# A change to a kernel

A Trainium2 kernel in raw Bass. Each change is traced through the code before it is run; then its result is given, and at the end why.

## The inputs

From the reference program:

~~~python
D_MODEL = 1024
BATCH = 1
SEQ = 512
DEPTH = 2
DEC_BATCH = 8
DEC_SEQ = 16
PAST_LEN = 256
CHUNK = 64
CONV_W = 4
EPS = 1e-6
SSD_HEADS = 16
SSD_HEAD_DIM = 64
SSD_INNER = SSD_HEADS * SSD_HEAD_DIM
SSD_GROUPS = 2
SSD_STATE = 64
SSD_CONV_DIM = SSD_INNER + 2 * SSD_GROUPS * SSD_STATE
LRU_WIDTH = 1024
LRU_BLOCKS = 16
LRU_BLOCK_DIM = LRU_WIDTH // LRU_BLOCKS
LRU_C = 8.0
PEER_HEADS = 8
PEER_KEYS = 128
PEER_EXPERTS = PEER_KEYS * PEER_KEYS
PEER_KEY_DIM = 256
PEER_TOPK = 16
PEER_BLOCK = 128
Z_END = SSD_INNER
XBC_END = Z_END + SSD_CONV_DIM
DT_END = XBC_END + SSD_HEADS
LX_END = DT_END + LRU_WIDTH
LY_END = LX_END + LRU_WIDTH
GS_END = LY_END + D_MODEL
IN_COLS = GS_END + D_MODEL
kernel_name = 'hybrid_ssd_rglru_peer_stream_step'
~~~

The reference program's inputs, by name, type and shape:

~~~text
x_prompt: float32 [1, 512, 1024]
x_sample: float32 [8, 16, 1024]
c_prompt: float32 [1, 1024]
c_sample: float32 [8, 1024]
state_ssd: float32 [2, 8, 16, 64, 64]
state_ssd_conv: float32 [2, 8, 3, 1280]
state_lru: float32 [2, 8, 1024]
state_lru_conv: float32 [2, 8, 3, 1024]
ln1_w: float32 [2, 1024]
ln2_w: float32 [2, 1024]
w_mod: float32 [2, 1024, 6144]
b_mod: float32 [2, 6144]
w_in: float32 [2, 1024, 6416]
ssd_conv_w: float32 [2, 4, 1280]
ssd_conv_b: float32 [2, 1280]
ssd_dt_bias: float32 [2, 16]
ssd_a_log: float32 [2, 16]
ssd_d: float32 [2, 16]
ssd_norm_w: float32 [2, 1024]
lru_conv_w: float32 [2, 4, 1024]
lru_conv_b: float32 [2, 1024]
lru_wa: float32 [2, 16, 64, 64]
lru_ba: float32 [2, 1024]
lru_wx: float32 [2, 16, 64, 64]
lru_bx: float32 [2, 1024]
lru_lambda: float32 [2, 1024]
w_br_ssd: float32 [2, 1024, 1024]
w_br_lru: float32 [2, 1024, 1024]
w_out: float32 [2, 1024, 1024]
peer_wq: float32 [2, 1024, 2048]
peer_k1: float32 [2, 128, 128]
peer_k2: float32 [2, 128, 128]
peer_u: float32 [2, 16384, 1024]
peer_v: float32 [2, 16384, 1024]
final_norm_w: float32 [1024]
~~~

## The kernel

This version passes the check below. Parts that the changes do not touch are left out, as marked.

~~~python
import concourse.bass as bass
from concourse import mybir
from contextlib import ExitStack
F32 = mybir.dt.float32
U32 = mybir.dt.uint32
ALU = mybir.AluOpType
ACT = mybir.ActivationFunctionType
AX = mybir.AxisListType
DEPTH, D, P = 2, 1024, 128
KT = D // P
H = P // 2
SEQ, STREAMS, SLEN = 512, 8, 16
TT = SEQ + STREAMS * SLEN
NT = TT // P
HEADS, HD, NS = 16, 64, 64
CONVC = D + 4 * NS
W = 4
HIST = W - 1
# ... lines 19 to 26 left out
Z0, X0, DT0, LX0, LY0, GS0, GL0 = 0, D, D + CONVC, D + CONVC + HEADS, 2 * D + CONVC + HEADS, 3 * D + CONVC + HEADS, \
    4 * D + CONVC + HEADS
NEG = -3.0e38
# ... lines 30 to 36 stand in the diff
OPENS = [LAYER.index(l) for l in range(DEPTH)]
ENDS = [OPENS[l] + len(GROUPS[l]) - 1 for l in range(DEPTH)]
STARTS = {LAYER[r] * NT + FIRST[r]: r for r in range(REGIONS)}
KEPT = {s: i for l in range(DEPTH) for i, s in enumerate(s for s in range(l * NT, l * NT + NT) if s not in STARTS)}
# ... lines 41 to 45 left out
N1_SQ = (0, 0, 1, 1, 2, 2, 3, 3)
N2_SQ = (2, 3, 4, 5, 6, 7, 8, 9)
# ... lines 48 to 54 stand in the diff
    b["OUT"] = b["M"] + 33
    b["Q"] = b["OUT"] + 18
    b["END"] = b["Q"] + 22
    return b
BASE = [bases(r) for r in range(REGIONS)]
# ... lines 60 to 66 stand in the diff
    return SHARE[max((BASE[r][name], name) for name in SHARE if BASE[r][name] <= i)[1]]
TAKE_OUT, TURN_OUT, ADD = (2, 3), (3, 5), (4, 6)
TURN_H, COPY_H = ((5, 6), (8, 11)), ((6, 7), (9, 12))
def around(s, p):
# ... lines 71 to 74 left out
    past = BLOCKS * s + block - 1 if i >= BLOCKS * (passes(s) - 1) and BLOCKS * s + block else None
    if s == 0 and i == BLOCKS:
# ... lines 77 to 83 stand in the diff
    fresh = [(0, p) for p in range(PAIRS)]
    for i in range(LENGTH[0]):
# ... lines 86 to 141 left out
    return sum(1 for u in range(s + 1) if same_group(u))
# ... lines 143 to 148 left out
def segment(s, u):
    i, place = divmod(u, length(s))
    h, block = divmod(i, BLOCKS)
# ... lines 152 to 161 stand in the diff
    ctx = ExitStack()
    with ctx:
        def sb(name, shape, dt=F32):
            return ctx.enter_context(nc.sbuf_tensor(name, shape, dt))
        def sem(name):
            return ctx.enter_context(nc.semaphore(name))
# ... lines 168 to 175 stand in the diff
        U = {n: sem("setup_" + n) for n in ("c", "exp", "ax", "vectors")}
        projected = sem("projected")
        S = {n: sem(n) for n in PER}
        E = {n: sem("peer_" + n) for n in ("ready", "spread", "dots", "gelu", "wgt", "diag", "used", "osb", "h_turned", "h_rows",
                                           "o_turned", "o_read", "exp_in", "exp_out")}
        F = {n: sem("final_" + n) for n in ("sq", "sum", "mean", "root", "y", "turned", "copied")}
        stepped = sem("dve_step")
        def at(name, n, i=0):
            return n * PER[name] + i + 1
# ... lines 185 to 206 left out
        blend = sb("blend", [P, P])
# ... lines 208 to 210 left out
        modE = sb("modE", [P, DEPTH, 6 * KT, 9])
# ... lines 212 to 215 left out
        after = [sb(f"after{s}", [P, P]) for s in range(2)]
# ... lines 217 to 221 left out
        tails = sb("tails", [P, 18, 27])
# ... lines 223 to 231 left out
        lruN = sb("lruN", [P, KT, 9])
        first8 = sb("first8", [P, 8])
        RM = 10624
        region = sb("region", [P, RM])
# ... lines 236 to 238 left out
        def room(lo, *shape):
            n = 1
            for s in shape:
                n *= s
            assert lo + n <= RM, (lo, n)
            v = region[:, lo:lo + n]
            if len(shape) == 2:
                return v.rearrange("p (a b) -> p a b", a=shape[0])
            if len(shape) == 3:
                return v.rearrange("p (a b c) -> p a b c", a=shape[0], b=shape[1])
            return v
        def b16(ap, n=SLEN):
            return ap.unsqueeze(len(ap.shape)).to_broadcast([*ap.shape, n])
# ... lines 252 to 258 left out
        def by_stream(v):
            return v.rearrange("p (b t) -> p b t", t=SLEN)
        class Layout:
            def __init__(self, r):
# ... lines 263 to 267 left out
                self.xbc = room(0, 10, N)
                self.gates = room(8 * N, 2, N)
                self.lx = room(10 * N, KT, N)
                self.mixed = room(18 * N, KT, N)
                self.m1 = room(26 * N, N)
                self.sq4 = room(0, 4, N)
                self.rs = room(4 * N, N)
                at = 10 * N
# ... lines 276 to 290 stand in the diff
                z = 18 * N
                self.zth, self.zsq, self.zt, self.zrs = room(z, 2, N), room(z + 2 * N, 2, N), room(z + 4 * N, N), room(z + 5 * N, N)
                self.lpad = room(24 * N, 2, self.pad + 1)
                self.lacc = room(24 * N + 2 * (self.pad + 1), self.pad + 1)
                self.lru = [room(18 * N + i * N, N) for i in range(8)]
                self.rec = room(26 * N, N)
                self.qT = room(10 * N, 2, 2, N)
            def streams(self, v):
                return v[:, HIST + self.PN:self.pad].rearrange("p (b t) -> p b t", b=STREAMS)
# ... lines 300 to 304 left out
        with nc.Block() as block:
            @block.sync
            def _(sp):
                n = 0
                def load(src, size=D):
                    nonlocal n
                    if n >= SLOTS:
                        sp.wait_ge(projected, n - SLOTS + 1)
                    sp.dma_start(wslot[:, n % SLOTS, 0:size], src).then_inc(wready[n % SLOTS], 16)
# ... lines 314 to 316 left out
                def mod_chunk(c):
                    if c >= 4:
                        sp.wait_ge(S["mod_main"], c - 3)
                    sp.dma_start(mod_slab[:, c % 4, :], a["w_modt"].rearrange("l c p k -> p (l c) k")[:, c, :]).then_inc(mod_in[c % 4], 16)
                sp.dma_start(xT[:], a["x_t"].rearrange("p (k t) -> p k t", k=KT)).then_inc(loaded["x"], 16)
                sp.dma_start(cin, a["c_t"].rearrange("p (k s) -> p k s", k=KT)).then_inc(loaded["c"], 16)
                sp.dma_start(vec[:], a["vectors"].rearrange("p (l c) -> p l c", l=DEPTH)).then_inc(loaded["vec"], 16)
                for c in range(4):
                    mod_chunk(c)
                def small_ones(l):
                    if l:
                        sp.wait_ge(S["dt_mm"], OPENS[l])
                        sp.wait_ge(S["xfill"], at("xfill", OPENS[l] - 1, 17))
                        sp.wait_ge(S["scores"], at("scores", OPENS[l] - 1, 7))
                    sp.dma_start(wdt[:], a["w_dt"].rearrange("p (l c) -> p l c", l=DEPTH)[:, l, :]).then_inc(loaded["wdt"], 16)
                    sp.dma_start(histT[:], a["histories"].rearrange("p (l j c) -> p l j c", l=DEPTH, j=18)[:, l, :, :]).then_inc(loaded["hist"], 16)
                    sp.dma_start(kT[:], a["keys"].rearrange("p (l i k) -> p l i k", l=DEPTH, i=2)[:, l, :, :]).then_inc(loaded["keys"], 16)
# ... lines 334 to 347 stand in the diff
                    if r == OPENS[l]:
                        small_ones(l)
# ... lines 350 to 426 left out
            def _(pe):
# ... lines 428 to 519 left out
                def ssd_tile(r, u, i):
# ... lines 521 to 541 left out
                    if i in (2, 3):
                        for q in (2 * i - 4, 2 * i - 3):
                            pe.wait_ge(*((S["ea"], at("ea", tt, q)) if i == 2 else (S["e"], at("e", tt, q - 2))))
                            pe.matmul(bank(5 + q % 2), after[s][:], heads4(q), start=True, stop=True).then_inc(S["seg"], 1)
                    if i in (4, 5):
                        q = i - 4
                        pe.wait_ge(S["w"], at("w", tt, q))
                        if q == 0:
                            pe.wait_ge(S["xdt"], at("xdt", tt))
# ... lines 551 to 557 left out
                        if not s:
                            rows = slice(64 * q, 64 * q + 64)
# ... lines 560 to 565 left out
                    if i == 5 and not s:
                        pe.wait_ge(S["xw"], at("xw", tt))
                        pe.wait_ge(S["btok"], at("btok", tt))
                        pe.wait_ge(S["e"], at("e", tt, 2))
                        for q in range(2):
                            last = pe.matmul(bank(5)[64 * q:64 * q + 64, :], lay.btok[:, q * NS:(q + 1) * NS],
                                             lay.xw[:, 8 * q:8 * q + 8, :].rearrange("p h c -> p (h c)"), start=True, stop=True)
                        last.then_inc(S["stadd"], 1)
# ... lines 574 to 590 stand in the diff
                        pe.wait_ge(S["dtax"], l + 1)
                        for j in range(8):
# ... lines 593 to 609 stand in the diff
                        last.then_inc(S["stout"], 1)
                def ssd_stage(r, i):
                    for u in range(COUNT[r]):
                        ssd_tile(r, u, i - 6 * u)
                def z_stage(r, i):
                    lay = G[r]
                    l = lay.l
                    if 0 <= i < 8:
# ... lines 618 to 621 left out
                        else:
                            pe.wait_ge(S["ys"], at("ys", l * 4 + lay.t + lay.nt - 1, i))
# ... lines 624 to 630 left out
                def lx_stage(r, i):
                    lay = G[r]
                    if 0 <= i < 8:
                        if i < 2:
                            pe.wait_ge(S["zg"], at("zg", r, 6 + i))
                        else:
                            pe.wait_ge(S["xfill"], at("xfill", r, 10 + i - 2))
# ... lines 638 to 841 left out
            def _(act):
                def norm(n, i, squares, mean):
# ... lines 844 to 858 left out
                    if mean + 3 <= i < mean + 7:
                        for k in (2 * (i - mean - 3), 2 * (i - mean - 3) + 1):
# ... lines 861 to 865 left out
                            act.activation(v, v, ACT.Identity, scale=modE[:, l, scale * KT + k, 0:1],
                                           bias=modE[:, l, shift * KT + k, 0:1]).then_inc(S["modulated"], 1)
                def modulation(c):
# ... lines 869 to 871 left out
                    if c == 12:
                        act.wait_ge(S["state"], at("state", 0, COUNT[0]))
                    act.activation(mod_row, bank(5), ACT.Copy).then_inc(S["mod_row"], 1)
                def fill(r, j, xpad):
# ... lines 876 to 879 left out
                    act.wait_ge(projected, POS[r, "X" if j < 10 else "LX"] + (j if j < 10 else j - 10) + 1)
                    if j % 10 >= 2 or j in (10, 11):
                        act.wait_ge(S["conved"], at("conved", r, j - 2))
                    if not lay.first:
                        act.activation(x[:, 0:HIST], carry[:, j, :], ACT.Copy)
# ... lines 885 to 893 stand in the diff
                        if i == 1 and lay.first:
                            act.wait_ge(S["zeroed"], at("zeroed", lay.l, 0))
                        elif i == 1 and lay.sample:
                            act.wait_ge(loaded["hist"], 16 * (lay.l + 1))
                        fill(r, i - 1, lay.xpad)
                    if 2 <= i < 12:
                        j = i - 2
                        act.wait_ge(S["conved"], at("conved", r, j))
                        if j >= 2:
# ... lines 903 to 910 stand in the diff
                        act.wait_ge(S["dt_ax"], r + 1)
                        n = lay.nt * HEADS
                        act.activation(spw[:, 0, 0:n], spw[:, 0, 0:n], ACT.Exp).then_inc(S["dt_ex"], 1)
                def ssd_tile(r, u, i):
# ... lines 915 to 918 left out
                    if i == 1:
                        act.wait_ge(S["front"], tt + 1)
                        if tt:
                            act.wait_ge(S["xw"], tt)
                            act.wait_ge(S["state"], at("state", l, t))
                        act.activation(ex[:], bank(7)[:, 0:48], ACT.Exp).then_inc(S["ex"], 1)
                    if i == 2:
                        for hh in range(2):
# ... lines 927 to 929 left out
                            act.activation(lay.ea[:, 4 * hh:4 * hh + 4, :].rearrange("p h q -> p (h q)"), bank(5 + hh), ACT.Exp)\
                               .then_inc(S["ea"], 1)
# ... lines 932 to 936 left out
                    if s:
                        dst = a["new_ssd_sample"].rearrange("l b (i hh) p n -> (hh p) l i b n", hh=2)
                        if i == 8:
                            act.wait_ge(S["dec"], l + 1)
# ... lines 941 to 947 stand in the diff
                            out = a["new_ssd_prompt"].rearrange("l o (q j hh) p n -> (hh p) (l o) q j n", q=2, hh=2)
# ... lines 949 to 959 stand in the diff
                def z_stage(r, i):
                    lay = G[r]
                    if 1 <= i < 9:
                        j = i - 1
                        act.wait_ge(projected, POS[r, "Z"] + j + 1)
                        if j >= 2:
                            act.wait_ge(S["zg"], at("zg", r, j - 2))
                        act.activation(lay.zth[:, j % 2, :], bank(3 + j % 2)[:, 0:lay.N], ACT.Tanh, scale=0.5).then_inc(S["zth"], 1)
                    if 2 <= i < 10:
# ... lines 969 to 972 left out
                        act.activation(lay.zsq[:, j % 2, :], lay.xbc[:, j, :], ACT.Square).then_inc(S["zsq"], 1)
# ... lines 974 to 976 left out
                def lx_stage(r, i):
                    lay = G[r]
# ... lines 979 to 984 stand in the diff
                def lru_stage(r, i):
# ... lines 986 to 992 left out
                    if 1 <= i < 9:
                        k = i - 1
                        R, I, Gl = (lay.lru[2 * n + k % 2] for n in (0, 1, 3))
                        if k >= 2:
                            act.wait_ge(S["lr_fin"], at("lr_fin", r, k - 2))
# ... lines 998 to 1000 left out
                        act.wait_ge(projected, POS[r, "LRU"] + 2 * k + 2)
                        act.activation(R, bank(5)[:, 0:lay.N], ACT.Tanh, scale=0.5, bias=vec[:, l, BA + k:BA + k + 1]).then_inc(S["gates_read"], 1)
                        act.activation(I, bank(6)[:, 0:lay.N], ACT.Tanh, scale=0.5, bias=vec[:, l, BX + k:BX + k + 1]).then_inc(S["gates_read"], 1)
                        act.wait_ge(S["gates_read"], at("gates_read", r, 2 * k))
                        act.activation(R, R, ACT.Tanh, scale=lamH[:, l, k:k + 1], bias=lamH[:, l, k:k + 1]).then_inc(S["lr_t"], 1)
                        act.activation(Gl, bank(3 + k % 2)[:, 0:lay.N], ACT.Gelu_apprx_tanh).then_inc(S["lr_g"], 1)
                def merge_stage(r, i):
                    lay = G[r]
                    l = lay.l
                    if 1 <= i < 33 and i % 2:
                        j, q = divmod(i - 1, 4)
                        q //= 2
                        act.wait_ge(projected, POS[r, "M"] + 4 * j + 2 * q + 1)
# ... lines 1014 to 1017 left out
                        act.activation(lay.gates[:, q, :], bank(3 + 2 * q)[:, 0:lay.N], ACT.Tanh, scale=0.5).then_inc(S["mg"], 1)
                    if lay.sample and 3 <= i < 17 and i % 2:
# ... lines 1020 to 1028 stand in the diff
                            name, lo, hi = (("conv", 0, 4), ("conv", 4, 8), ("conv", 8, 10), ("lconv", 0, 4), ("lconv", 4, 8))[n]
                            new_p, new_s = a["new_ssd_conv_prompt" if name == "conv" else "new_lru_conv_prompt"], \
                                a["new_ssd_conv_sample" if name == "conv" else "new_lru_conv_sample"]
                            w = (hi - lo) * P
                            act.dma_start(new_p.rearrange("l b w c -> (l b w) c")[l * 3:l * 3 + 3, lo * P:hi * P], rows[0:3, 0:w]).then_inc(written, 16)
                            act.dma_start(new_s.rearrange("l b w c -> (l b w) c")[l * 24:l * 24 + 24, lo * P:hi * P], rows[3:27, 0:w]).then_inc(written, 16)
                        else:
                            c = slice((n - 5) * 512, (n - 4) * 512)
                            act.dma_start(a["new_lru_prompt"].rearrange("l b c -> (l b) c")[l:l + 1, c], rows[0:1, :]).then_inc(written, 16)
                            act.dma_start(a["new_lru_sample"].rearrange("l b c -> (l b) c")[l * 8:l * 8 + 8, c], rows[1:9, :]).then_inc(written, 16)
                def q_stage(r, i):
                    lay = G[r]
                    l, s = lay.l, lay.l * NT + lay.t
                    if i == 1 and r == 0:
                        act.wait_ge(S["qturn"], 1)
                        for half in range(2):
                            act.activation(hrow[:, 0, half * 512:(half + 1) * 512], bank(5 + half), ACT.Copy).then_inc(E["h_rows"], 1)
                    if 1 <= i < 17:
                        n = i - 1
                        j, q = divmod(n, 2)
                        act.wait_ge(projected, POS[r, "Q"] + n + 1)
                        if j >= 2:
                            act.wait_ge(S["scores"], at("scores", r, j - 2))
                        act.activation(lay.qT[:, j % 2, q, :], bank(3 + q)[:, 0:lay.N], ACT.Copy).then_inc(S["q_taken"], 1)
# ... lines 1053 to 1061 left out
                def final(t, i):
# ... lines 1063 to 1076 left out
                    if i == 7:
                        act.wait_ge(F["copied"], 2 * t + 2)
                        dst = a["y_prompt"].rearrange("o (t p) d -> p (o t) d", p=P)[:, t, :] if t < 4 else a["y_sample"].rearrange("b t d -> (b t) d")
# ... lines 1080 to 1149 left out
                act.activation(negA[:], vec[:, :, ALOG:ALOG + HEADS], ACT.Exp).then_inc(U["exp"], 1)
# ... lines 1151 to 1158 left out
                for e, steps in PLAN:
                    for r, i in steps[:1]:
                        mix(r, i)
                    if e:
                        pair(*e)
# ... lines 1164 to 1171 stand in the diff
                def st(ins):
                    nonlocal steps_done
                    ins.then_inc(stepped, 1)
                    steps_done += 1
# ... lines 1176 to 1199 left out
                def norm(n, i, mean):
# ... lines 1201 to 1213 left out
                    if i == mean + 6 and lay.sample:
# ... lines 1215 to 1219 left out
                        dve.tensor_tensor(v, v, b16(modE[:, l, shift * KT:(shift + 1) * KT, 1:9]), ALU.add).then_inc(S["sampled"], 1)
                def modulation(c):
# ... lines 1222 to 1227 left out
                    if i in (3, 9):
                        v = modE[:, l, 4 * i - 4:4 * i + 4, :]
                        ln = LN1 if i == 3 else LN2
                        dve.scalar_tensor_tensor(v, v, 1.0, b16(vec[:, l, ln:ln + KT], 9), ALU.add, ALU.mult).then_inc(S["modset"], 1)
# ... lines 1232 to 1235 left out
                def convolve(r, j, xpad, acc):
# ... lines 1237 to 1240 left out
                    jj = j if j < 10 else j - 10
                    dve.wait_ge(S["xfill"], at("xfill", r, j))
                    if 2 <= j < 10:
                        dve.wait_ge(S["xth"], at("xth", r, j - 2))
# ... lines 1245 to 1247 left out
                    if j == 10 and lay.sample:
                        dve.wait_ge(S["sadd"], at("sadd", l, 7))
# ... lines 1250 to 1256 stand in the diff
                    w = lambda k: vec[:, l, wcol + k * n + jj:wcol + k * n + jj + 1]
                    st(dve.tensor_scalar(y, x[:, 0:NY], w(0), vec[:, l, bcol + jj:bcol + jj + 1], ALU.mult, ALU.add))
# ... lines 1259 to 1261 left out
                        settle()
                    if j < 10:
# ... lines 1264 to 1271 stand in the diff
                def x_stage(r, i):
                    lay = G[r]
                    l = lay.l
                    n = lay.nt * HEADS
                    v = dt[:, 0:lay.nt, :].rearrange("p t h -> p (t h)")
                    if i == 0 and lay.first:
                        dve.memset(lay.xpad[:, :, 0:HIST], 0.0).then_inc(S["zeroed"], 1)
                    if i == 1:
                        dve.wait_ge(S["dt_mm"], r + 1)
                        dve.tensor_tensor(dt[:, 0:lay.nt, :], bank(7)[:, 0:n].rearrange("p (t h) -> p t h", h=HEADS),
                                          vec[:, l, DTB:DTB + HEADS].unsqueeze(1).to_broadcast([P, lay.nt, HEADS]), ALU.add)\
# ... lines 1283 to 1287 left out
                    if 2 <= i < 12:
                        j = i - 2
# ... lines 1290 to 1297 stand in the diff
                    if i == 3:
                        dve.wait_ge(S["dt_ex"], r + 1)
                        softplus_out(v, n, v)
                        dve.tensor_tensor(dta[:, 0:lay.nt, :], dt[:, 0:lay.nt, :],
                                          negA[:, l:l + 1, :].to_broadcast([P, lay.nt, HEADS]), ALU.mult).then_inc(S["dt"], 1)
                def ssd_tile(r, u, i):
# ... lines 1304 to 1308 left out
                    ys = lay.xbc[:, 0:KT, tok]
                    if i == 0:
                        if t == 0:
                            dve.memset(stT[:], 0.0).then_inc(S["state"], 1)
                        if u == 0:
                            dve.wait_ge(S["dt"], r + 1)
                            dve.wait_ge(S["silued"], at("silued", r, 9))
                            if l and lay.first:
                                dve.wait_ge(written, 256)
# ... lines 1318 to 1321 left out
                    if i == 1:
                        dve.wait_ge(S["front"], tt + 1)
                        dve.tensor_tensor(lay.xdt, bank(3, 2).rearrange("p (h c) -> p h c", h=HEADS), b16(dt[:, u, :], HD), ALU.mult)\
                           .then_inc(S["xdt"], 1)
                        dve.wait_ge(S["ex"], tt + 1)
                        dve.tensor_copy(lay.btok, bank(7)[:, 384:512]).then_inc(S["btok"], 1)
                        dve.tensor_tensor(lay.cbm, bank(7)[:, 64:320].rearrange("p (g q) -> p g q", g=2),
                                          upto[s][:].unsqueeze(1).to_broadcast([P, 2, P]), ALU.mult).then_inc(S["cbm"], 1)
                    if i == 2:
                        dve.wait_ge(S["xdt"], tt + 1)
                        dve.tensor_tensor(lay.xw, lay.xdt, b16(ex[:, 16:32], HD), ALU.mult).then_inc(S["xw"], 1)
                        dve.wait_ge(S["ea"], at("ea", tt, 1))
                        dve.tensor_tensor(lay.ea, lay.ea, lay.xbc[:, 9:10, tok].to_broadcast([P, KT, P]), ALU.mult).then_inc(S["cw"], 1)
                        st(dve.tensor_tensor(ys, ys, b16(vec[:, l, DD:DD + KT], P), ALU.mult))
                    if i in (3, 4):
                        q = i - 3
                        dve.wait_ge(S["e"], at("e", tt, 2 * q + 1))
                        dve.wait_ge(S["cbm"], tt + 1)
                        v = lay.e[:, 8 * q:8 * q + 8, :]
                        dve.tensor_tensor(v, v, lay.cbm[:, q, :].unsqueeze(1).to_broadcast([P, 8, P]), ALU.mult).then_inc(S["w"], 1)
                    if i in (5, 6) and not s:
# ... lines 1343 to 1346 left out
                        dve.tensor_tensor(v, bank(3 + q).rearrange("p (k q) -> p k q", k=4), v, ALU.add).then_inc(S["ys"], 1)
                    if i == 6 and not s:
                        dve.wait_ge(S["state"], at("state", l, t))
                        for q in range(2):
                            rows = slice(64 * q, 64 * q + 64)
# ... lines 1352 to 1356 left out
                    if s and i == 6:
                        dve.wait_ge(S["y"], at("y", tt, 1))
                        dve.tensor_copy(lay.dtax, b16(dta[:, u, :], HD)).then_inc(S["dtax"], 1)
                        dve.wait_ge(S["btok"], tt + 1)
                        for q in range(2):
                            ins = dve.tensor_tensor(lay.bm[:, q, :].rearrange("p (b n) -> p b n", b=STREAMS),
# ... lines 1363 to 1379 stand in the diff
                            dve.tensor_tensor(v, v, bank(5 + j % 2).rearrange("p (b n) -> p b n", b=STREAMS), ALU.add).then_inc(S["sadded"], 1)
                def ssd_stage(r, i):
                    for u in range(COUNT[r]):
                        ssd_tile(r, u, i - 6 * u)
                def z_stage(r, i):
                    lay = G[r]
                    l = lay.l
                    if 1 <= i < 9:
                        j = i - 1
                        if j == 0:
                            dve.wait_ge(*((S["ysoff"], l + 1) if lay.sample else (S["ys"], at("ys", l * 4 + lay.t + lay.nt - 1, 1))))
# ... lines 1391 to 1395 left out
                        dve.tensor_tensor(lay.xbc[:, j, :], lay.xbc[:, j, :], lay.zt, ALU.mult).then_inc(S["zg"], 1)
# ... lines 1397 to 1407 left out
                def lx_stage(r, i):
                    lay = G[r]
                    if i == 0 and lay.first:
                        dve.memset(lay.lpad[:, :, 0:HIST], 0.0).then_inc(S["zeroed"], 1)
                    if 1 <= i < 9:
                        convolve(r, 10 + i - 1, lay.lpad, lay.lacc)
                def lru_stage(r, i):
                    lay = G[r]
                    l = lay.l
                    if 2 <= i < 10:
                        k = i - 2
                        A, X, Q, Gl = (lay.lru[2 * n + k % 2] for n in range(4))
                        settle()
                        dve.wait_ge(S["lr_root"], at("lr_root", r, k))
                        st(dve.tensor_tensor(X, X, Q, ALU.mult))
                        settle()
                        if not lay.first:
                            st(dve.scalar_tensor_tensor(X[:, 0:1], A[:, 0:1], hlast[:, k:k + 1], X[:, 0:1], ALU.mult, ALU.add))
# ... lines 1426 to 1432 stand in the diff
                            st(dve.memset(a0, 0.0))
                            settle()
# ... lines 1435 to 1442 stand in the diff
                        settle()
                        dve.tensor_tensor(lay.lx[:, k, :], Gl, Q, ALU.mult).then_inc(S["lr_fin"], 1)
                    if 1 <= i < 9:
                        k = i - 1
                        A, X, Q, Gl = (lay.lru[2 * n + k % 2] for n in range(4))
                        dve.wait_ge(S["lr_t"], at("lr_t", r, k))
                        st(dve.tensor_scalar(lay.rec, A, -1.0, 1.0, ALU.mult, ALU.add))
                        dve.tensor_scalar(Q, A, -1.0, 1e-30, ALU.mult, ALU.max).then_inc(S["lr_q"], 1)
# ... lines 1451 to 1454 left out
                        st(dve.scalar_tensor_tensor(A, A, 1.0, lay.rec, ALU.add, ALU.mult))
                        st(dve.tensor_tensor(X, X, lay.rec, ALU.mult))
                def merge_stage(r, i):
                    lay = G[r]
                    if 2 <= i < 33 and i % 4 == 2:
                        j = i // 4
                        dve.wait_ge(S["mg"], at("mg", r, 2 * j))
# ... lines 1462 to 1467 stand in the diff
                        m = lay.mixed[:, j, :]
                        dve.wait_ge(S["mg"], at("mg", r, 2 * j + 1))
                        dve.wait_ge(projected, POS[r, "M"] + 4 * j + 4)
# ... lines 1471 to 1474 left out
                def out_stage(r, i):
                    lay = G[r]
                    l = lay.l
                    if 1 <= i < 9:
                        k = i - 1
                        o = bank(3 + k % 2)
                        dve.wait_ge(projected, POS[r, "OUT"] + k + 1)
                        x = xT[:, k, lay.t0:lay.t0 + lay.PN]
                        ins = dve.scalar_tensor_tensor(x, o[:, 0:lay.PN], modE[:, l, 2 * KT + k, 0:1], x, ALU.mult, ALU.add)
                        if lay.sample:
# ... lines 1485 to 1491 stand in the diff
                def top16(src, work, vals, places, n):
# ... lines 1493 to 1751 left out
~~~

## The check

Each version is built for the chip and then run in the instruction-level simulator with its race detector on. The run must end, and the outputs must be finite and agree with the reference within bounds. A version can fail by a data race, a semaphore race, a deadlock, NaN or inf, wrong values, a read of memory that it has not written, or a refusal by the build. The simulator fills memory that was never written with NaN and refuses most reads of bytes that still belong to an earlier tile. The race detector takes semaphore waits and drains, with what follows from them, as order. Queue order serves between TensorE's matmuls and transposes, except in the row-tile case below; on another engine it does not order a compute instruction's write after an earlier compute instruction's read, whatever the distance. It also counts as data races, when nothing orders them, two engines on one PSUM bank and 32-partition quadrant, reads included; two matmuls from different row tiles of one tiling mode into one bank and quadrant; and two Pool instructions in which different Q7 cores both read or both write the same 16 partitions, the cores being counted from each operand's start partition. A wait on an engine's compute instruction covers its earlier compute instructions. Most reads of SBUF or PSUM bytes last written under another tensor's name are refused, padding included.

## Change 1, to the kernel above

~~~diff
--- before.py
+++ after.py
@@ -30,7 +30,7 @@
 RING = 8
 SLOTS = 4
 TILES_E = DEPTH * NT
-GROUPS = (((0, 2), (2, 1), (3, 2)), ((0, 2), (2, 1), (3, 2)))
+GROUPS = (((0, 2), (2, 1), (3, 2)), ((0, 3), (3, 2)))
 REGION = [(l, *group) for l in range(DEPTH) for group in GROUPS[l]]
 REGIONS = len(REGION)
 LAYER, FIRST, COUNT = zip(*REGION)
@@ -48,7 +48,7 @@
 def bases(r):
     b = {"N1": 0, "X": 12}
     b["S"] = b["X"] + 13
-    b["Z"] = b["S"] + 6 * COUNT[r] + (3 if r in ENDS else 1)
+    b["Z"] = b["S"] + 6 * COUNT[r] + (4 if r in ENDS else 1)
     b["LX"] = b["Z"] + 8
     b["LRU"] = b["LX"] + 9
     b["M"] = b["LRU"] + 8
@@ -60,7 +60,7 @@
 LENGTH = [BASE[r]["END"] for r in range(REGIONS)]
 FINAL = 8
 MOD_AT = {**{c: c for c in range(4)}, **{BASE[0]["X"] + c: 4 + c for c in range(8)}, **{BASE[0]["Z"] + c: 12 + c for c in range(12)}}
-SHARE = {"N1": 4, "X": 14, "S": 10, "Z": 18, "LX": 17, "LRU": 25, "M": 17, "OUT": 10, "Q": 24}
+SHARE = {"N1": 3, "X": 12, "S": 9, "Z": 12, "LX": 12, "LRU": 20, "M": 12, "OUT": 7, "Q": 22}
 def share(r, i):
     if r >= REGIONS:
         return 1
@@ -77,7 +77,7 @@
         past = None
     after = (s, (block + 1) % BLOCKS) if i + 1 < BLOCKS * passes(s) else (s + 1, 0) if s + 1 < TILES_E else None
     return past, after, place // 2
-SPANS = (None, (16, 95), (96, 184), (194, 304), (305, 394), (395, 502))
+SPANS = (None, (16, 80), (81, 185), (200, 317), (328, 509))
 def plan():
     out = []
     r, start = 0, BASE[0]["Q"] + 14
@@ -152,10 +152,12 @@
     return (i if s == 0 else 4 * BLOCKS // 2 + BLOCKS * (s - 1) + i), block, h * length(s) + place, place
 def spreads(s):
     return BLOCKS * BLOCKS * (s + 2)
+def state_slot(i):
+    return i % 2 if i < 8 else (i - 8) % 3
 def state_loads(l, i):
-    return sum(1 for u in range(DEPTH) for v in range(16) if (u, v) <= (l, i) and v % 5 == i % 5)
+    return sum(1 for u in range(DEPTH) for v in range(16) if (u, v) <= (l, i) and state_slot(v) == state_slot(i))
 def state_stores(l, j):
-    return sum(1 for u in range(DEPTH) for v in range(8) if (u, v) <= (l, j) and (8 + v) % 5 == (8 + j) % 5)
+    return sum(1 for u in range(DEPTH) for v in range(8) if (u, v) <= (l, j) and v % 3 == j % 3)
 def chosen(r):
     return PH * sum(COUNT[0:r])
 def build(nc, a):
@@ -168,8 +170,8 @@
         gathered = [sem(f"gathered_{n}") for n in range(RING)]
         wready = [sem(f"weight_ready_{s}") for s in range(SLOTS)]
         mod_in = [sem(f"mod_in_{s}") for s in range(4)]
-        state_in = [sem(f"state_in_{s}") for s in range(5)]
-        state_out = [sem(f"state_out_{s}") for s in range(5)]
+        state_in = [sem(f"state_in_{s}") for s in range(3)]
+        state_out = [sem(f"state_out_{s}") for s in range(3)]
         written = sem("written")
         loaded = {n: sem("loaded_" + n) for n in ("x", "vec", "c", "keys", "hist", "wdt")}
         consts = sem("consts")
@@ -276,15 +278,15 @@
                 self.e = room(at, HEADS, P)
                 self.bm = room(at, 2, STREAMS * NS)
                 self.dtax = room(at + 1024, HEADS, HD)
-                self.ea = room(at + 2048, KT, P)
-                self.xdt = room(at + 3072, HEADS, HD)
-                self.stout = room(at + 3584, 512)
-                self.cbm = room(at + 4096, 2, P)
-                self.btok = room(at + 4352, P)
-                self.xw = room(at + 4480, HEADS, HD)
+                self.xw = room(at + 2048, HEADS, HD)
+                self.ea = room(at + 3072, KT, P)
+                self.xdt = room(at + 4096, HEADS, HD)
+                self.cbm = room(at + 5120, 2, P)
+                self.btok = room(at + 5376, P)
+                self.stout = room(at + 1024, 512)
                 if self.sample:
-                    self.states = room(at + 5504, 5, 512)
-                    self.tail_rows = room(27 * N, 7, 512)
+                    self.states = (room(at + 5504, 512), room(at + 6016, 512), room(at + 1536, 512))
+                    self.tail_rows = room(22 * N, 3, 512)
                 self.xpad = room(10 * N, 2, self.pad + 1)
                 self.xacc = room(10 * N + 2 * (self.pad + 1), 2, self.pad + 1)
                 self.xth = room(10 * N + 4 * (self.pad + 1), 2, N)
@@ -334,14 +336,15 @@
                 def states(l):
                     lay = G[ENDS[l]]
                     for i in range(16):
-                        slot = i % 5
-                        if i >= 5:
-                            if i - 5 < 8:
-                                sp.wait_ge(S["yoff"], at("yoff", l, i - 5))
-                            else:
-                                sp.wait_ge(state_out[slot], 16 * state_stores(l, i - 13))
+                        slot = state_slot(i)
+                        if 2 <= i < 10:
+                            sp.wait_ge(S["yoff"], at("yoff", l, i - 2))
+                        elif i == 10:
+                            sp.wait_ge(S["dec"], l + 1)
+                        elif i > 10:
+                            sp.wait_ge(state_out[slot], 16 * state_stores(l, i - 11))
                         name = "states_t" if i < 8 else "states_n"
-                        sp.dma_start(lay.states[:, slot, :], a[name].rearrange("l i p c -> p (l i) c")[:, l * 8 + i % 8, :])\
+                        sp.dma_start(lay.states[slot], a[name].rearrange("l i p c -> p (l i) c")[:, l * 8 + i % 8, :])\
                           .then_inc(state_in[slot], 16)
                 for r in range(REGIONS):
                     l = LAYER[r]
@@ -574,17 +577,17 @@
                     if s:
                         stream_parts(l, lay, tt, i)
                 def stream_parts(l, lay, tt, i):
-                    if 5 <= i <= 7:
+                    if 5 <= i <= 8:
                         if i == 5:
                             pe.wait_ge(S["e"], at("e", tt, 3))
-                        for b in ((0, 1), (2, 3, 4), (5, 6, 7))[i - 5]:
-                            pe.wait_ge(state_in[b % 5], 16 * state_loads(l, b))
+                        for b in (2 * i - 10, 2 * i - 9):
+                            pe.wait_ge(state_in[b % 2], 16 * state_loads(l, b))
                             for j in range(8):
                                 po = 64 * (j % 2)
                                 for q in range(2):
                                     rows = slice(64 * q, 64 * q + 64)
                                     last = pe.matmul(bank(5 + q)[po:po + 64, j // 2 * P + b * SLEN:j // 2 * P + (b + 1) * SLEN],
-                                                     lay.states[rows, b % 5, j * HD:(j + 1) * HD],
+                                                     lay.states[b % 2][rows, j * HD:(j + 1) * HD],
                                                      lay.ea[rows, j, b * SLEN:(b + 1) * SLEN], start=True, stop=True)
                             last.then_inc(S["yoff"], 1)
                     if i == 7:
@@ -593,17 +596,17 @@
                             last = pe.matmul(bank(7)[:, j * 8:(j + 1) * 8], lay.dtax[:, 2 * j:2 * j + 2, :].rearrange("p h c -> p (h c)"),
                                              stream_of[:], start=True, stop=True)
                         last.then_inc(S["dec"], 1)
-                    if 9 <= i <= 12:
+                    if 10 <= i <= 13:
                         pe.wait_ge(S["bm"], l + 1)
                         pe.wait_ge(S["xw"], at("xw", tt))
-                        for j in (2 * i - 18, 2 * i - 17):
+                        for j in (2 * i - 20, 2 * i - 19):
                             if j < 2:
                                 pe.wait_ge(S["ysoff"], l + 1)
                             else:
                                 pe.wait_ge(S["sadded"], at("sadded", l, j - 2))
                             pe.matmul(bank(5 + j % 2), lay.xw[:, 2 * j:2 * j + 2, :].rearrange("p h c -> p (h c)"), lay.bm[:, j // 4, :],
                                       start=True, stop=True).then_inc(S["sadd"], 1)
-                    if i == 9:
+                    if i == 10:
                         pe.wait_ge(S["dece"], l + 1)
                         for j in range(4):
                             last = pe.transpose(bank(7)[:, j * P:(j + 1) * P], stT[:, j * P:(j + 1) * P], ident[:])
@@ -885,9 +888,9 @@
                     if not lay.sample:
                         act.activation(x[:, HIST:lay.pad], o[:, 0:lay.N], ACT.Copy).then_inc(S["xfill"], 1)
                         return
-                    act.activation(x[:, HIST:HIST + P], o[:, 0:P], ACT.Copy)
+                    act.activation(x[:, HIST:HIST + lay.PN], o[:, 0:lay.PN], ACT.Copy)
                     act.activation(lay.streams(x)[:, :, 0:HIST], histT[:, j, :].rearrange("p (b t) -> p b t", b=STREAMS), ACT.Copy)
-                    act.activation(lay.streams(x)[:, :, HIST:], by_stream(o[:, P:2 * P]), ACT.Copy).then_inc(S["xfill"], 1)
+                    act.activation(lay.streams(x)[:, :, HIST:], by_stream(o[:, lay.PN:lay.N]), ACT.Copy).then_inc(S["xfill"], 1)
                 def x_stage(r, i):
                     lay = G[r]
                     if 1 <= i < 11:
@@ -903,8 +906,8 @@
                             act.wait_ge(S["silued"], at("silued", r, j - 2))
                         y = lay.xacc[:, j % 2, :]
                         if lay.sample:
-                            act.activation(lay.xth[:, j % 2, 0:P], y[:, 0:P], ACT.Tanh)
-                            act.activation(by_stream(lay.xth[:, j % 2, P:2 * P]), lay.streams(y)[:, :, 0:SLEN], ACT.Tanh).then_inc(S["xth"], 1)
+                            act.activation(lay.xth[:, j % 2, 0:lay.PN], y[:, 0:lay.PN], ACT.Tanh)
+                            act.activation(by_stream(lay.xth[:, j % 2, lay.PN:lay.N]), lay.streams(y)[:, :, 0:SLEN], ACT.Tanh).then_inc(S["xth"], 1)
                         else:
                             act.activation(lay.xth[:, j % 2, :], y[:, 0:lay.N], ACT.Tanh).then_inc(S["xth"], 1)
                     if i == 2:
@@ -941,7 +944,7 @@
                             if l:
                                 act.wait_ge(S["sadded"], at("sadded", l - 1, 7))
                             act.activation(dece[:], bank(7)[:, 0:64], ACT.Exp).then_inc(S["dece"], 1)
-                        if i == 10:
+                        if i == 11:
                             act.wait_ge(S["stout"], l + 1)
                             act.activation(lay.stout, bank(7), ACT.Copy).then_inc(S["stcopy"], 1)
                             act.wait_ge(S["stcopy"], l + 1)
@@ -949,11 +952,11 @@
                             v = lay.stout.rearrange("p (j q n) -> p q j n", j=4, q=2)
                             for q in range(2):
                                 act.dma_start(out[:, l, q, :, :], v[:, q, :, :]).then_inc(written, 16)
-                        if 11 <= i <= 14:
-                            for j in (2 * i - 22, 2 * i - 21):
+                        if 12 <= i <= 15:
+                            for j in (2 * i - 24, 2 * i - 23):
                                 act.wait_ge(S["sadded"], at("sadded", l, j))
-                                act.dma_start(dst[:, l, j, :, :], lay.states[:, (8 + j) % 5, :].rearrange("p (b n) -> p b n", b=STREAMS))\
-                                   .then_inc(state_out[(8 + j) % 5], 16)
+                                act.dma_start(dst[:, l, j, :, :], lay.states[j % 3].rearrange("p (b n) -> p b n", b=STREAMS))\
+                                   .then_inc(state_out[j % 3], 16)
                 def ssd_stage(r, i):
                     for u in range(COUNT[r]):
                         ssd_tile(r, u, i - 6 * u)
@@ -979,6 +982,8 @@
                     if 1 <= i < 9:
                         if i == 1 and lay.sample:
                             act.wait_ge(written, lay.l * 256 + 32)
+                            for j in range(5, 8):
+                                act.wait_ge(state_out[j % 3], 16 * state_stores(lay.l, j))
                         elif i == 1 and lay.first:
                             act.wait_ge(S["zeroed"], at("zeroed", lay.l, 1))
                         fill(r, 10 + i - 1, lay.lpad)
@@ -1020,9 +1025,10 @@
                         n = (i - 3) // 2
                         act.wait_ge(S["tail_t"], at("tail_t", l, n))
                         if n == 0:
-                            for j in range(3, 8):
-                                act.wait_ge(state_out[(8 + j) % 5], 16 * state_stores(l, j))
-                        rows = lay.tail_rows[0:27, n, :] if n < 5 else lay.tail_rows[0:9, n, :]
+                            act.wait_ge(S["lr_fin"], at("lr_fin", r, 7))
+                        elif n >= 3:
+                            act.wait_ge(written, l * 256 + 32 + 32 * n)
+                        rows = lay.tail_rows[0:27, n % 3, :] if n < 5 else lay.tail_rows[0:9, n % 3, :]
                         act.activation(rows, bank(7)[0:27 if n < 5 else 9, :], ACT.Copy).then_inc(S["tail_c"], 1)
                         act.wait_ge(S["tail_c"], at("tail_c", l, n))
                         if n < 5:
@@ -1164,8 +1170,8 @@
                     for r, i in steps[1:]:
                         mix(r, i)
                 act.wait_ge(written, WRITTEN + 16 * NT)
-                for slot in range(5):
-                    act.wait_ge(state_out[slot], 16 * sum(1 for l in range(DEPTH) for j in range(8) if (8 + j) % 5 == slot))
+                for slot in range(3):
+                    act.wait_ge(state_out[slot], 16 * state_stores(DEPTH - 1, 6 + slot if slot < 2 else 5))
             @block.vector
             def _(dve):
                 steps_done = 0
@@ -1250,7 +1256,7 @@
                     x = xpad[:, j % 2, :]
                     y = acc[:, j % 2, 0:NY] if j < 10 else acc[:, 0:NY]
                     if lay.sample:
-                        st(dve.tensor_copy(tails[:, j, 0:HIST], x[:, P:P + HIST]))
+                        st(dve.tensor_copy(tails[:, j, 0:HIST], x[:, lay.PN:lay.PN + HIST]))
                         st(dve.tensor_copy(tails[:, j, HIST:27].rearrange("p (b t) -> p b t", b=STREAMS), lay.streams(x)[:, :, SLEN:]))
                     else:
                         st(dve.tensor_copy(carry[:, j, :], x[:, lay.N:lay.N + HIST]))
@@ -1264,8 +1270,8 @@
                         dve.scalar_tensor_tensor(y, x[:, HIST:HIST + NY], w(3), y, ALU.mult, ALU.add).then_inc(S["conved"], 1)
                     elif lay.sample:
                         ys = lay.streams(acc)[:, :, 0:SLEN]
-                        st(dve.scalar_tensor_tensor(lay.lx[:, jj, 0:P], x[:, HIST:HIST + P], w(3), y[:, 0:P], ALU.mult, ALU.add))
-                        dve.scalar_tensor_tensor(by_stream(lay.lx[:, jj, P:2 * P]), lay.streams(x)[:, :, HIST:], w(3), ys,
+                        st(dve.scalar_tensor_tensor(lay.lx[:, jj, 0:lay.PN], x[:, HIST:HIST + lay.PN], w(3), y[:, 0:lay.PN], ALU.mult, ALU.add))
+                        dve.scalar_tensor_tensor(by_stream(lay.lx[:, jj, lay.PN:lay.N]), lay.streams(x)[:, :, HIST:], w(3), ys,
                                                  ALU.mult, ALU.add).then_inc(S["conved"], 1)
                     else:
                         dve.scalar_tensor_tensor(lay.lx[:, jj, :], x[:, HIST:HIST + NY], w(3), y, ALU.mult, ALU.add).then_inc(S["conved"], 1)
@@ -1290,8 +1296,8 @@
                         y, th = lay.xacc[:, j % 2, :], lay.xth[:, j % 2, :]
                         dve.wait_ge(S["xth"], at("xth", r, j))
                         if lay.sample:
-                            st(dve.scalar_tensor_tensor(lay.xbc[:, j, 0:P], th[:, 0:P], 1.0, y[:, 0:P], ALU.add, ALU.mult))
-                            dve.scalar_tensor_tensor(by_stream(lay.xbc[:, j, P:2 * P]), by_stream(th[:, P:2 * P]), 1.0,
+                            st(dve.scalar_tensor_tensor(lay.xbc[:, j, 0:lay.PN], th[:, 0:lay.PN], 1.0, y[:, 0:lay.PN], ALU.add, ALU.mult))
+                            dve.scalar_tensor_tensor(by_stream(lay.xbc[:, j, lay.PN:lay.N]), by_stream(th[:, lay.PN:lay.N]), 1.0,
                                                      lay.streams(y)[:, :, 0:SLEN], ALU.add, ALU.mult).then_inc(S["silued"], 1)
                         else:
                             dve.scalar_tensor_tensor(lay.xbc[:, j, :], th, 1.0, y[:, 0:lay.N], ALU.add, ALU.mult).then_inc(S["silued"], 1)
@@ -1363,17 +1369,17 @@
                                                     lay.btok[:, q * NS:(q + 1) * NS].unsqueeze(1).to_broadcast([P, STREAMS, NS]),
                                                     b16(stream_of[:], NS), ALU.mult)
                         ins.then_inc(S["bm"], 1)
-                    if s and i == 8:
+                    if s and i == 9:
                         settle()
                         dve.wait_ge(S["yoff"], at("yoff", l, 7))
                         st(dve.tensor_tensor(ys, bank(3, 2).rearrange("p (k q) -> p k q", k=KT), ys, ALU.add))
                         settle()
                         dve.tensor_tensor(ys, bank(5, 2).rearrange("p (k q) -> p k q", k=KT), ys, ALU.add).then_inc(S["ysoff"], 1)
-                    if s and 10 <= i <= 13:
+                    if s and 11 <= i <= 14:
                         dve.wait_ge(S["dece"], l + 1)
-                        for j in (2 * i - 20, 2 * i - 19):
-                            v = lay.states[:, (8 + j) % 5, :].rearrange("p (b n) -> p b n", b=STREAMS)
-                            dve.wait_ge(state_in[(8 + j) % 5], 16 * state_loads(l, 8 + j))
+                        for j in (2 * i - 22, 2 * i - 21):
+                            v = lay.states[j % 3].rearrange("p (b n) -> p b n", b=STREAMS)
+                            dve.wait_ge(state_in[j % 3], 16 * state_loads(l, 8 + j))
                             st(dve.tensor_tensor(v, v, b16(dece[:, 8 * j:8 * j + 8], NS), ALU.mult))
                             settle()
                             dve.wait_ge(S["sadd"], at("sadd", l, j))
@@ -1426,7 +1432,7 @@
                             settle()
                         if lay.sample:
                             h0 = vec[:, l, H0:H0 + 64].rearrange("p (b k) -> p b k", k=KT)[:, :, k:k + 1]
-                            a0, x0 = (by_stream(v)[:, 8:16, 0:1] for v in (A, X))
+                            a0, x0 = (by_stream(v[:, lay.PN:lay.N])[:, :, 0:1] for v in (A, X))
                             st(dve.tensor_tensor(first8[:].unsqueeze(2), a0, h0, ALU.mult))
                             settle()
                             st(dve.tensor_tensor(x0, x0, first8[:].unsqueeze(2), ALU.add))
@@ -1435,8 +1441,8 @@
                         st(dve.tensor_tensor_scan(Q, A, X, 0.0, ALU.mult, ALU.add))
                         settle()
                         if lay.sample:
-                            st(dve.tensor_copy(lruN[:, k:k + 1, 1:9], by_stream(Q)[:, 8:16, SLEN - 1:SLEN].rearrange("p b o -> p o b")))
-                            st(dve.tensor_copy(lruN[:, k:k + 1, 0:1], Q[:, P - 1:P].unsqueeze(1)))
+                            st(dve.tensor_copy(lruN[:, k:k + 1, 1:9], by_stream(Q[:, lay.PN:lay.N])[:, :, SLEN - 1:SLEN].rearrange("p b o -> p o b")))
+                            st(dve.tensor_copy(lruN[:, k:k + 1, 0:1], Q[:, lay.PN - 1:lay.PN].unsqueeze(1)))
                         else:
                             st(dve.tensor_copy(hlast[:, k:k + 1], Q[:, lay.N - 1:lay.N]))
                         dve.wait_ge(S["lr_g"], at("lr_g", r, k))
@@ -1462,6 +1468,8 @@
                         dve.wait_ge(projected, POS[r, "M"] + 4 * j + 2)
                         if j:
                             dve.wait_ge(S["merged"], at("merged", r, j - 1))
+                        if lay.sample and j == 4:
+                            dve.wait_ge(written, (lay.l + 1) * 256)
                         dve.scalar_tensor_tensor(lay.m1, lay.gates[:, 0, :], 1.0, bank(4)[:, 0:lay.N], ALU.add, ALU.mult).then_inc(S["m1"], 1)
                     if 4 <= i < 33 and i % 4 == 0:
                         j = i // 4 - 1
@@ -1485,7 +1493,7 @@
                             if k:
                                 dve.wait_ge(S["x_new"], at("x_new", r, k - 1))
                             x = xT[:, k, SEQ:TT]
-                            st(dve.tensor_tensor(by_stream(blend[:]), by_stream(o[:, P:2 * P]), b16(modE[:, l, 2 * KT + k, 1:9]), ALU.mult))
+                            st(dve.tensor_tensor(by_stream(blend[:]), by_stream(o[:, lay.PN:lay.N]), b16(modE[:, l, 2 * KT + k, 1:9]), ALU.mult))
                             settle()
                             ins = dve.tensor_tensor(x, x, blend[:], ALU.add)
                         ins.then_inc(S["x_new"], 1)
~~~

### Trace

1. Diff in order.
 - `GROUPS`: layer 1 becomes (0,3),(3,2). Layer 0 stays (0,2),(2,1),(3,2), so there are five regions.
 - `bases`, `SHARE`, `SPANS`: the ending region's S stretch gains one step, and the pacing is retuned.
 - `state_slot`, loads and stores: five state slots become two for i<8 and three for i>=8. `state_in` and `state_out` shrink to three.
 - `Layout`: `xw`, `ea`, `xdt`, `cbm`, `btok`, `stout`, `states` and `tail_rows` move inside `region`.
 - SP `states`: new waits on `yoff`, `dec` and `state_out`.
 - PE, ACT, DVE: the stream steps move one later, and tile indexing P becomes `lay.PN`.
 - ACT `lx_stage` and `merge_stage`: new waits, and tail slot `n % 3`.
 - DVE `merge_stage`: one wait on `written` at j == 4. The final drain covers three slots.

2. Does the wider region fit? For r=3, N=384. `m1` ends at 27*384 = 10368. With pad 387, `lacc` ends at 9216+3*388 = 10380. `btok` ends at 3840+5504 = 9344. All are below 10624 floats, and 384 columns stay below the 512 of one bank. For the sample regions N=256: `states[1]` ends at 2560+6528 = 9088 and `tail_rows` at 5632+1536 = 7168. Space closes.

3. Is the PN indexing right? In both layers the ending group is (3,2): one prompt tile and one stream tile. The old code used `P:2 * P`, so PN = 128 and N = 256. `by_stream(v[:, lay.PN:lay.N])[:, :, 0:1]` gives the same eight columns as the old `[:, 8:16, 0:1]`. These hunks preserve the addresses.

4. Do the state slots recycle correctly?
 - Loads i=0,1 go to slots 0,1. Load i=2 waits for `yoff` of 0, i=7 for `yoff` of 5, i=8 (slot 0) for `yoff` of 6, and i=9 (slot 1) for `yoff` of 7.
 - Load i=10 goes to slot 2 at 4096..4608, which is the second half of `dtax` (3584..4608). It waits on `dec`, whose matmuls are the readers of `dtax`.
 - Load i=11 (slot 0) waits for store j=0, and i=15 (slot 1) for store j=4.
 - `state_loads` for layer 0: slot 0 has i=0,2,4,6,8,11,14, so i=8 needs 5*16 = 80. PE and DVE use the same function.
 - `stout` at 3584..4096 is written by ACT after `S["stout"]`, which follows `dec` on PE, so the `dtax` reads are covered.
 - `lx_stage` waits for stores 5, 6 and 7, one in each slot, and for 32 on `written`, before DVE fills `lx` over 2560..4608. This part closes. The SP waits before `states(l)` are left out.

5. Do the one-step shifts agree? `yoff` is produced at i=5..8 in pairs, DVE's ysoff step is i=9, `sadd` is at 10..13, the DVE add at 11..14 and the ACT store at 12..15. Each consumer follows its producer by a step. At i=10 DVE's `ysoff` has already been issued, so no cycle appears there.

6. Does moved `xw` collide with Z? For N=256, `xw` is at+2048 = 4608..5632. `z = 18 * N` = 4608: `zth` occupies 4608..5120 and `zsq` 5120..5632, exactly `xw`. Before, `ea` was there, and its last reader was `yoff`; `xw` was at 7040..8064.
 Z starts at S step 6*2+4 = 16, which is local step 10 of u=1. PE reads `xw` for `sadd`: j=0,1 at local 10, j=2,3 at 11, j=4,5 at 12, j=6,7 at 13.
 ACT writes `zth` slot 0 (heads 0..3, j=0,1) at Z step 1, local 11, after `projected` for Z 0. That can cover j=0,1 if PE issues them before its Z 0. `zth` slot 1 (j=2,3) likewise follows Z 1.
 `zsq` slot 0 (5120..5376, heads 8..11, j=4,5) is written at Z step 2, local 12. The latest PE event that ACT has printed a wait for by then is Z 1 at local 11, plus `sadded` 0,1. The `sadd` j=4,5 matmuls of local 12 wait for `sadded` 2,3, so they may come later than this write. The lines just before `zsq` are left out, so a further wait there cannot be excluded. This is a likely race.

7. Does the new `tail_rows` collide with merge buffers? `room(22 * N, 3, 512)` gives slot 0 at 5632..6144, slot 1 at 6144..6656 and slot 2 at 6656..7168. `mixed` is 18N..26N = 4608..6656, so slots 0 and 1 cover mixed[4..7]. `m1 = room(26 * N, N)` is 6656..6912, and the diff leaves it alone. Slot 2 therefore covers all of `m1` on partitions 0..26. The old position, 27N = 6912, began just past `m1`.

8. Which waits guard slots 0 and 1? At n=0 ACT waits for `lr_fin` 7, which covers the LRU buffers and `rec`. The first DVE write to mixed[4] is behind `wait_ge(written, (lay.l + 1) * 256)`. The total per layer is 32 + 7*32 = 256, so all tail DMAs have landed. For n=3 ACT waits for l*256+32+96, all earlier tails. Slots 0 and 1 close.

9. Which wait guards slot 2 against `m1`? Slot 2 is used at n=2 (i=7) and n=5 (i=13). DVE writes `m1` for j=1 at i=6, j=2 at i=10, j=3 at i=14, and reads it at i=8, 12, 16.
 At i=7 ACT performs the gate tanh giving `mg` 2j+1 = 3, and then copies `bank(7)[0:27, :]` over 6656..7168. DVE's read of `m1` for j=1 needs `mg` 3, `projected` and left-out waits. Since `mg` 3 is issued before the copy, it does not order the copy. ACT's printed waits for n=2 before its copy are only `tail_t`; `lr_fin` was awaited at n=0.
 In the other direction, DVE's j=2 write waits for `mg` of 4, `projected` and `merged` of 1. `mg` 4 is issued by ACT at i=9, after the copy, so that wait covers the copy itself. It does not cover the `act.dma_start` of `rows[0:3, 0:w]` and `rows[3:27, 0:w]` (w=256, exactly the columns of `m1`). Their completion is counted by `written`, which DVE first checks at j=4 and ACT at n=3, which is i=9 after that step's `mg`.
 So the DMA read of slot 2 and DVE's `m1` write for j=2 have no order in the printed code. The Trainium skill's DMA page makes the full semaphore increment the evidence that a transfer has finished; issuing it proves nothing.

10. Is n=5 any better? ACT copies nine rows into slot 2 at i=13 after `mg` 7 (j=3, q=1) was signalled, while DVE's j=3 write of `m1` at i=14 waits only for `mg` 6. The DMAs that then read slot 2 and this write have no order in the printed code either, and the LRU output rows may be overwritten.

11. Forecast. The slot cycle, waits on `written` and PN indexing hold. Slot 2 of `tail_rows` lies on `m1`, with ACT, DMA and DVE using the same bytes and a guard only from j=4 on. A second likely overlap is `xw` under `zsq`. Both are unordered accesses first of all, with wrong values as the consequence, so a data race is the forecast.

Verdict before the run: it fails with a data race (chance of passing: 6 in 100).

### Result

The version failed with a data race.

~~~text
RaceCondition: Single-core race (core 0)
WRITE(region) without proper synchronization with prior op READ(region) which is PE instruction #3587, but this WRITE is only synchronized with PE instructions through #3578.
Prior Instruction I-10899 :  PE Matmult wait:S[sadded]>=3 out=[dt.float32@psum_set+2560:[[4096, 128], [1, 512]]] in=[dt.float32@region_set+3072:[[10624, 128], [1, 512]], dt.float32@region_set+5120:[[10624, 128], [1, 128]]] start_tensor_calc=True stop_tensor_calc=True tile_size=(128, 128) tile_position=(0, 0)  update:S[sadd]++1
Current Instruction I-23422 : ACT Activation wait:S[zg]>=17 out=[dt.float32@region_set+5120:[[10624, 128], [1, 256]]] in=[dt.float32@region_set:[[10624, 128], [1, 256]], 0, 1, 0] func=ActivationFunctionType.Square  update:S[zsq]++1
~~~

## Trying a fix

Steps 6 and 7 found both overlaps. Step 6: ACT's `Square` at `region` 5120 (`zg` 17, eight columns blocks into `xw`) meets PE #3587, the `sadd` j=4 read of the same bytes, beyond #3578. Step 7's `tail_rows` slot 2 on `m1` is mended too.

~~~diff
--- before.py
+++ after.py
@@ -287,9 +287,9 @@
                 if self.sample:
                     self.states = (room(at + 5504, 512), room(at + 6016, 512), room(at + 1536, 512))
-                    self.tail_rows = room(22 * N, 3, 512)
+                    self.tail_rows = room(27 * N, 3, 512)
                 self.xpad = room(10 * N, 2, self.pad + 1)
                 self.xacc = room(10 * N + 2 * (self.pad + 1), 2, self.pad + 1)
                 self.xth = room(10 * N + 4 * (self.pad + 1), 2, N)
-                z = 18 * N
+                z = at + 6528 if self.sample else 18 * N
                 self.zth, self.zsq, self.zt, self.zrs = room(z, 2, N), room(z + 2 * N, 2, N), room(z + 4 * N, N), room(z + 5 * N, N)
                 self.lpad = room(24 * N, 2, self.pad + 1)
~~~

With N=256 the Z buffers take 9088..10624, just past `states[1]` and exactly up to `RM`, so `xw` stays whole until its last `sadd`. `tail_rows` takes 6912..8448, past `m1`; the state stores there are awaited before `lx_stage` fills. No wait is added, so no new cycle arises. What remains is a fault hidden behind the first, such as a left-out wait, the SP order around `states(l)`, or the layer 1 counts of `written`. Chance of passing: 68 in 100.

The patched version passed the check.

The pass confirms that the moved Z buffers end the reported race. It does not prove the `tail_rows` move, which no run tested alone, and the patched version was not run on a chip. The patch cures the fault without a wait; in the sample regions it gives up the change's packing of Z over `xw` and uses `region` up to `RM`.

## Why change 1 failed

The check's rule decides: a write must be ordered after an earlier read on another engine. Before the change `ea` lay under `zth` and `zsq`, its `yoff` reads finished before `ysoff`, and `xw` stood apart at 7040..8064. The change put `xw` there instead. The `zg` that ACT awaits follows `ysoff`, which covers the `yoff` reads but not the `sadd` read of j=4. The Trainium skill's architecture page says that engines run in parallel and unsynchronised sharing is a real hazard, so a chip could multiply overwritten weights (not run).

The trace in hindsight. The forecast was right. Step 6 decided it: it named the reported pair, though step 11 put the tail overlap first.

Step 10 is false: "after `mg` 7 (j=3, q=1) was signalled" at i=13. There `divmod(12, 4)` gives j=3, q=0, hence `mg` 6; 7 comes at i=15. Its "waits only for `mg` 6" omits `projected` and `merged`.

Step 6's doubt about left-out waits is settled by the message: no wait on ACT covers the j=4 read. The tail overlap on `m1` of steps 7 to 9 was neither reported nor run alone; the patched version moves `tail_rows` to 27*N = 6912, past `m1`, so lacks it.

To carry over. When a buffer is moved inside a shared region, recompute its range against every other stage's buffers for each tile count, and check that the first write to the shared bytes is ordered, by a wait or an explicit drain or by what follows from them, after the last reads of the moved buffer there.
